# Gate-logit products with stacked high and low weight halves, folded by a constant matrix, and an earlier start for the input row statistics

A Trainium2 kernel in raw Bass, reviewed for correctness before it was run.

## The reference

~~~python
import jax, jax.numpy as jnp
from jax import lax
import numpy as np
D_MODEL = 2048
BATCH = 1
SEQ = 512
DEPTH = 1
N_META = 16
CHUNK = 64
N_HEADS_A = 8
HEAD_DIM_K = 128
HEAD_DIM_V = 128
QK_DIM = N_HEADS_A * HEAD_DIM_K
V_DIM = N_HEADS_A * HEAD_DIM_V
CONV_K = 4
POOL_WINDOWS = (2, 4, 8, 16)
N_POOL_GROUPS = 4
POOL_GROUP_DIM = 256
POOL_DIM = N_POOL_GROUPS * POOL_GROUP_DIM
FFN_DIM = -(-(8 * D_MODEL) // (3 * 256)) * 256
RMS_EPS = 1e-6
L2_EPS = 1e-6
IN_SIZES = (QK_DIM, QK_DIM, V_DIM, V_DIM, N_HEADS_A, N_HEADS_A, POOL_DIM, D_MODEL, D_MODEL)
IN_DIM = QK_DIM * 2 + V_DIM * 2 + N_HEADS_A * 2 + POOL_DIM + D_MODEL * 2
kernel_name = 'hybrid_gated_deltanet_multiscale_pool_block'
def rms_norm(x, w):
    xf = x.astype(jnp.float32)
    y = xf * lax.rsqrt(jnp.mean(xf * xf, axis=-1, keepdims=True) + RMS_EPS)
    return (y * w.astype(jnp.float32)).astype(x.dtype)
def l2_norm(x):
    return x * lax.rsqrt(jnp.sum(x * x, axis=-1, keepdims=True) + L2_EPS)
def causal_dwconv(x, w):
    return lax.conv_general_dilated(
        x, w.astype(x.dtype)[:, None, :], window_strides=(1,), padding=[(CONV_K - 1, 0)],
        dimension_numbers=('NWC', 'WIO', 'NWC'), feature_group_count=x.shape[-1])
def gated_delta_rule_chunked(q, k, v, beta, g):
    B, T, H, DK = q.shape
    DV = v.shape[-1]
    N = T // CHUNK
    def to_chunks(a):
        return a.reshape(B, N, CHUNK, H, a.shape[-1]).transpose(0, 1, 3, 2, 4)
    qc = to_chunks(q * (DK ** -0.5))
    kc = to_chunks(k)
    vc = to_chunks(v)
    bc = beta.reshape(B, N, CHUNK, H).transpose(0, 1, 3, 2)
    gc = jnp.cumsum(g.reshape(B, N, CHUNK, H).transpose(0, 1, 3, 2), axis=-1)
    incl = jnp.tril(jnp.ones((CHUNK, CHUNK), dtype=bool))
    strict = jnp.tril(jnp.ones((CHUNK, CHUNK), dtype=bool), k=-1)
    diff = gc[..., :, None] - gc[..., None, :]
    decay = jnp.exp(jnp.where(incl, diff, -jnp.inf))
    kb = kc * bc[..., None]
    a_mat = jnp.where(strict, jnp.einsum('bnhid,bnhjd->bnhij', kb, kc) * decay, 0.0)
    eye = jnp.broadcast_to(jnp.eye(CHUNK, dtype=jnp.float32), a_mat.shape)
    t_mat = lax.linalg.triangular_solve(a_mat, eye, left_side=True, lower=True, unit_diagonal=True)
    u = jnp.einsum('bnhij,bnhjd->bnhid', t_mat, vc * bc[..., None])
    w = jnp.einsum('bnhij,bnhjd->bnhid', t_mat, kb * jnp.exp(gc)[..., None])
    qk = jnp.einsum('bnhid,bnhjd->bnhij', qc, kc) * decay
    q_dec = qc * jnp.exp(gc)[..., None]
    k_dec = kc * jnp.exp(gc[..., -1:] - gc)[..., None]
    g_last = jnp.exp(gc[..., -1])
    def step(state, inp):
        u_n, w_n, qk_n, qd_n, kd_n, gl_n = inp
        v_new = u_n - jnp.einsum('bhcd,bhde->bhce', w_n, state)
        o_n = jnp.einsum('bhcd,bhde->bhce', qd_n, state) + jnp.einsum('bhij,bhje->bhie', qk_n, v_new)
        state = state * gl_n[..., None, None] + jnp.einsum('bhcd,bhce->bhde', kd_n, v_new)
        return state, o_n
    xs = tuple(jnp.moveaxis(a, 1, 0) for a in (u, w, qk, q_dec, k_dec, g_last))
    s0 = jnp.zeros((B, H, DK, DV), jnp.float32)
    _, o = lax.scan(step, s0, xs)
    return o.transpose(1, 0, 3, 2, 4).reshape(B, T, H, DV)
def causal_multiscale_pool(p):
    B, L, _ = p.shape
    pg = p.reshape(B, L, N_POOL_GROUPS, POOL_GROUP_DIM)
    csum = jnp.cumsum(pg, axis=1)
    t = jnp.arange(L)
    outs = []
    for gi, win in enumerate(POOL_WINDOWS):
        cg = csum[:, :, gi]
        shifted = jnp.pad(cg[:, :L - win], ((0, 0), (win, 0), (0, 0)))
        count = jnp.minimum(t + 1, win).astype(jnp.float32)[None, :, None]
        outs.append((cg - shifted) / count - pg[:, :, gi])
    return jnp.stack(outs, axis=2)
def hybrid_mixer(hn, w_in, conv_w, a_log, dt_bias, o_norm_w, w_proj_a, pool_w, pool_scale, w_proj_b, w_out):
    B, L, _ = hn.shape
    dt = hn.dtype
    split_idx = np.cumsum(IN_SIZES)[:-1].tolist()
    proj = hn @ w_in
    q, k, v, z, b_logit, a_logit, p, gate_a, gate_b = jnp.split(proj, split_idx, axis=-1)
    qkv = jax.nn.silu(causal_dwconv(jnp.concatenate([q, k, v], axis=-1), conv_w)).astype(jnp.float32)
    q, k, v = jnp.split(qkv, [QK_DIM, 2 * QK_DIM], axis=-1)
    q = l2_norm(q.reshape(B, L, N_HEADS_A, HEAD_DIM_K))
    k = l2_norm(k.reshape(B, L, N_HEADS_A, HEAD_DIM_K))
    v = v.reshape(B, L, N_HEADS_A, HEAD_DIM_V)
    beta = jax.nn.sigmoid(b_logit.astype(jnp.float32))
    g = -jnp.exp(a_log.astype(jnp.float32)) * jax.nn.softplus(
        a_logit.astype(jnp.float32) + dt_bias.astype(jnp.float32))
    pad = (-N_META) % CHUNK
    padt = lambda a: jnp.pad(a, ((0, 0), (pad, 0)) + ((0, 0),) * (a.ndim - 2))
    o = gated_delta_rule_chunked(padt(q), padt(k), padt(v), padt(beta), padt(g))[:, pad:]
    zf = z.astype(jnp.float32).reshape(B, L, N_HEADS_A, HEAD_DIM_V)
    o = o * lax.rsqrt(jnp.mean(o * o, axis=-1, keepdims=True) + RMS_EPS) * o_norm_w.astype(jnp.float32) * jax.nn.silu(zf)
    y_a = o.reshape(B, L, V_DIM).astype(dt) @ w_proj_a
    pooled = causal_multiscale_pool(p.astype(jnp.float32))
    zb = jnp.einsum('blgc,gcd->blgd', pooled, pool_w.astype(jnp.float32)).reshape(B, L, POOL_DIM)
    zb = zb * pool_scale.astype(jnp.float32)
    y_b = zb.astype(dt) @ w_proj_b
    merged = jax.nn.sigmoid(gate_a) * y_a + jax.nn.sigmoid(gate_b) * y_b
    return merged @ w_out
def swiglu_ffn(hn, w_gate, w_up, w_down):
    return (jax.nn.silu(hn @ w_gate) * (hn @ w_up)) @ w_down
def setup_inputs(seed: int = 0) -> dict:
    key = jax.random.key(seed)
    ks = jax.random.split(key, 20)
    f32 = jnp.float32
    nrm = lambda k, shape, scale: jax.random.normal(k, shape, f32) * scale
    gain = lambda k, shape: 1.0 + 0.02 * jax.random.normal(k, shape, f32)
    dt_init = jnp.exp(jax.random.uniform(ks[5], (DEPTH, N_HEADS_A), f32, np.log(1e-3), np.log(1e-1)))
    return {
        'x': nrm(ks[0], (BATCH, SEQ, D_MODEL), 1.0),
        'meta_tokens': nrm(ks[1], (N_META, D_MODEL), 1.0),
        'norm_mix_w': gain(ks[2], (DEPTH, D_MODEL)),
        'w_in': nrm(ks[3], (DEPTH, D_MODEL, IN_DIM), D_MODEL ** -0.5),
        'conv_w': nrm(ks[4], (DEPTH, CONV_K, 2 * QK_DIM + V_DIM), CONV_K ** -0.5),
        'a_log': jnp.log(jax.random.uniform(ks[6], (DEPTH, N_HEADS_A), f32, 1.0, 16.0)),
        'dt_bias': dt_init + jnp.log(-jnp.expm1(-dt_init)),
        'o_norm_w': gain(ks[7], (DEPTH, HEAD_DIM_V)),
        'w_proj_a': nrm(ks[8], (DEPTH, V_DIM, D_MODEL), V_DIM ** -0.5),
        'pool_w': nrm(ks[9], (DEPTH, N_POOL_GROUPS, POOL_GROUP_DIM, POOL_GROUP_DIM), POOL_GROUP_DIM ** -0.5),
        'pool_scale': gain(ks[10], (DEPTH, POOL_DIM)),
        'w_proj_b': nrm(ks[11], (DEPTH, POOL_DIM, D_MODEL), POOL_DIM ** -0.5),
        'w_out': nrm(ks[12], (DEPTH, D_MODEL, D_MODEL), D_MODEL ** -0.5),
        'norm_ffn_w': gain(ks[13], (DEPTH, D_MODEL)),
        'w_ffn_gate': nrm(ks[14], (DEPTH, D_MODEL, FFN_DIM), D_MODEL ** -0.5),
        'w_ffn_up': nrm(ks[15], (DEPTH, D_MODEL, FFN_DIM), D_MODEL ** -0.5),
        'w_ffn_down': nrm(ks[16], (DEPTH, FFN_DIM, D_MODEL), FFN_DIM ** -0.5),
        'norm_final_w': gain(ks[17], (D_MODEL,)),
    }
def reference(x, meta_tokens, norm_mix_w, w_in, conv_w, a_log, dt_bias, o_norm_w, w_proj_a, pool_w,
              pool_scale, w_proj_b, w_out, norm_ffn_w, w_ffn_gate, w_ffn_up, w_ffn_down, norm_final_w):
    B = x.shape[0]
    meta = jnp.broadcast_to(meta_tokens.astype(x.dtype)[None], (B, N_META, D_MODEL))
    h = jnp.concatenate([meta, x], axis=1)
    for l in range(DEPTH):
        h = h + hybrid_mixer(rms_norm(h, norm_mix_w[l]), w_in[l], conv_w[l], a_log[l], dt_bias[l], o_norm_w[l],
                             w_proj_a[l], pool_w[l], pool_scale[l], w_proj_b[l], w_out[l])
        h = h + swiglu_ffn(rms_norm(h, norm_ffn_w[l]), w_ffn_gate[l], w_ffn_up[l], w_ffn_down[l])
    h = rms_norm(h, norm_final_w)
    return h[:, N_META:]
_drawn_inputs = setup_inputs
def setup_inputs(seed=0):
    import zlib
    import numpy as np
    out = dict(_drawn_inputs(seed))
    spreads = {}
    factors = {'norm_mix_w': 3.821,
     'o_norm_w': 27.66,
     'pool_scale': 22.708,
     'norm_ffn_w': 14.935,
     'norm_final_w': 7.997}
    for name, (base, spread) in spreads.items():
        noise = np.random.default_rng([zlib.crc32(name.encode()), seed]).standard_normal(out[name].shape)
        drawn = base * np.exp(spread * noise) if base else spread * noise
        out[name] = __import__('jax').numpy.asarray(drawn.astype(out[name].dtype))
    for name, factor in factors.items():
        out[name] = (out[name] * factor).astype(out[name].dtype)
    return out
~~~

## The kernel before

This version passed the check below.

Parts that the change does not touch are left out, as marked.

~~~python
from contextlib import ExitStack
import numpy as np
import concourse.bass as bass
from concourse import mybir
from concourse.alu_op_type import AluOpType as ALU
F32 = mybir.dt.float32
F32R = mybir.dt.float32r
ACT = mybir.ActivationFunctionType
AX = mybir.AxisListType
P = 128
META = 16
SEQ = 512
TOK = META + SEQ
HALF = TOK // 2
D = 2048
KT = D // P
HEADS = 8
QT, K_T, VT = 0, HEADS, 2 * HEADS
CONV = 4
POOL_GROUPS = 4
FFN = 5632
RMS_EPS = 1e-6
L2_EPS = 1e-6
NEG = -1e30
COL_K = HEADS * P
COL_Z = 3 * HEADS * P
COL_AB = COL_Z + HEADS * P
COL_P = COL_AB + 2 * HEADS
COL_GATES = COL_P + POOL_GROUPS * 2 * P
SLOTS = 4
CHUNK = 1024
UNIT = 256
BLOCK = 512
N_A = 3 * HEADS * P // UNIT
N_KV = 2 * HEADS * P // UNIT
N_BESIDE = 2
N_POOL = HEADS * P // UNIT
N_Z = HEADS * P // UNIT
N_GATES = 2 * D // UNIT
N_MERGE = D // UNIT
N_OUT = D // BLOCK
N_FFN = FFN // BLOCK
TT = SEQ // P
CH = SEQ // P
GH = 4
LEVELS = 7
META_LEVELS = 4
N_CONSTS = 19 + 6 * LEVELS
STEPS = 24
BODY_CHUNKS = N_GATES * 4 // CH
PIECE = 24 * BODY_CHUNKS // (2 * STEPS)
FREE = dict(a_copied=2, conv_done=2, qkv_ready=2, gate_freed=2, gates_stored=16, o_stored=1, p_copied=2,
            z_silu=2, z_y=2, z_lo=2, ya_gated=2, yb_gated=2, merged_sum=2, h1_ready=TT, h2_ready=TT,
            silu_ready=2, act_y=2, act_lo=2)
G_A = 0
G_GATES = G_A + N_A * 4
G_P = G_GATES + N_GATES * 4
G_Z = G_P + N_POOL * 4
G_MERGE = G_Z + N_Z * 4
G_OUT = G_MERGE + N_MERGE * 4
G_FFN = G_OUT + N_OUT * 8
G_END = G_FFN + N_FFN * 24
SEMAPHORES = """
rows_landed ab_landed small_landed poolw_landed scalew_landed
consts_built rows_turned vectors_ready vectors_more
x_squared x_rms_a x_rms x_diag x_turned x_weighted x_hi x_lo x_lo_v
h_squared h_summed
# ... lines 68 to 87 left out
def hybrid_block(nc, x, meta_tokens, norm_mix_w, w_in, conv_w, a_log, dt_bias, o_norm_w, w_proj_a, pool_w,
                 pool_scale, w_proj_b, w_out, norm_ffn_w, w_ffn_gate, w_ffn_up, w_ffn_down, norm_final_w, out):
    ctx = ExitStack()
    with ctx:
        S = {n: ctx.enter_context(nc.semaphore(n)) for n in SEMAPHORES}
        landed = [ctx.enter_context(nc.semaphore(f"weights_landed{i}")) for i in range(SLOTS)]
        x_landed = [ctx.enter_context(nc.semaphore(f"x_landed{i}")) for i in range(TT + 1)]
        gates_dram = nc.dram_tensor("gates_dram", [2 * D, SEQ], F32).ap()
# ... lines 96 to 132 left out
        B = [place(f"gdn{i}", [P, GH, P]) for i in range(14)]
        top[0] = tmp_at + 16 * SEQ * 4
        ext_at = top[0]
        gate_out = place("gate_out", [P, 2, SEQ])
        spare = place("spare", [P, 2, SEQ])
        poolw_at = top[0]
        top[0] += POOL_GROUPS * 2 * UNIT * 4
        XB = (B[3], B[13])
        mask_buf = (B[2], B[9])
        kept = B[10]
        xt = [place(f"xt{i}", [P, D], at=qkv_at + i * D * 4) for i in range(TT + 1)]
        x_junk = place("x_junk", [P, D], at=qkv_at + (TT + 1) * D * 4)
        rows_a = place("rows_a", [CONV * 3 * HEADS, P], at=qkv_at + (TT + 2) * D * 4)
        rows_b = place("rows_b", [2 * KT + HEADS + 1, P], at=qkv_at + (TT + 2) * D * 4 + 512)
        xy = [place(f"xy{i}", [P, 4, P], at=tmp_at + i * 2048) for i in range(4)]
        diag = [place(f"diag{i}", [P, P], at=ext_at + 4608 + 512 * i) for i in range(TT + 1)]
        conv_in = [place(f"conv_in{i}", [P, TOK + CONV - 1], at=tmp_at + 20480 + i * 2176) for i in range(2)]
        conv_acc = [place(f"conv_acc{i}", [P, TOK], at=tmp_at + 20480 + (2 + i) * 2176) for i in range(2)]
        ab_raw = place("ab_raw", [P, KT, 2 * HEADS], at=ext_at)
        ab_h = place("ab_h", [P, KT, 2 * HEADS], F32R, at=ext_at + 1024)
        ab_l = place("ab_l", [P, KT, 2 * HEADS], F32R, at=ext_at + 2048)
        lg = place("lg", [P, CH + 1, 2 * HEADS], at=ext_at + 3072)
        ab_t = [place(f"ab_t{i}", [P, CH + 1, HEADS], at=ext_at + 3392 + 192 * i) for i in range(4)]
        alog_b = place("alog_b", [P, HEADS], at=ext_at + 4224)
        dtb_b = place("dtb_b", [P, HEADS], at=ext_at + 4288)
        ab_cm = place("ab_cm", [2 * HEADS, SEQ], at=tmp_at)
        ab_cm_meta = place("ab_cm_meta", [2 * HEADS, HEADS, META], at=tmp_at + 2048)
        keep = place("keep", [P, LEVELS, P], at=poolw_at)
        strict = place("strict", [P, P], at=poolw_at + LEVELS * P * 4)
        meta_upper = place("meta_upper", [P, P], at=tmp_at + 29184)
        meta_block = place("meta_block", [P, P], at=tmp_at + 29184 + 512)
        meta_neg = place("meta_neg", [P, P], at=tmp_at + 29184 + 1024)
        meta_sel = place("meta_sel", [P, HEADS], at=tmp_at + 29184 + 1536)
        meta_u = place("meta_u", [P, HEADS, P], at=ext_at + 4096)
        (m_k, m_v, m_square, m_decay, m_kd, m_beta_v, m_x, m_t, m_nt, m_tt) = (B[i // 4][:, i % 4, :] for i in range(10))
        m_level, m_masks = B[3], B[4]
        o_hi = place("o_hi", [P, HEADS, SEQ], F32R, at=tmp_at)
        o_lo = place("o_lo", [P, HEADS, SEQ], F32R, at=tmp_at + HEADS * SEQ * 4)
        p_in = place("p_in", [P, HEADS, TOK], at=kv_at)
        pooled = place("pooled", [P, HEADS, SEQ], at=v_at)
        zt = place("zt", [P, 2, SEQ], at=ext_at)
        zy = place("zy", [P, 2, SEQ], at=ext_at + 4096)
        zb_hi = place("zb_hi", [P, HEADS, SEQ], F32R, at=kv_at)
        zb_lo = place("zb_lo", [P, HEADS, SEQ], F32R, at=v_at)
        poolw = place("poolw", [P, POOL_GROUPS, 2, UNIT], at=poolw_at)
# ... lines 178 to 196 left out
        PS = ctx.enter_context(nc.psum_tensor("psum", [P, 8, 512], F32))
# ... lines 198 to 245 left out
        def _(sp):
            def load_x(u, src, rows):
                sp.dma_start(xt[u][0:rows, :], src).then_inc(x_landed[u], 16)
            def load(g, g_static, src, k):
                if not (isinstance(g, int) and g < SLOTS):
                    sp.wait_ge(S["lo_ready"], g - (SLOTS - 1))
                s = slot(g_static)
                sp.dma_start(raw[s][:].rearrange("p (k n) -> p k n", k=k), src).then_inc(landed[s], 16)
            for name, count in FREE.items():
                sp.sem_inc(S[name], count)
# ... lines 256 to 264 left out
            for c in range(4):
                load(c, c, w_in_v[:, 4 * c:4 * c + 4, COL_K:COL_K + UNIT], 4)
            sp.dma_start(ab_raw[:, :, :], w_in_v[:, :, COL_AB:COL_AB + 2 * HEADS]).then_inc(S["ab_landed"], 16)
            sp.dma_start(alog_b[:, :], a_log[0].partition_broadcast(P)).then_inc(S["small_landed"], 16)
            sp.dma_start(dtb_b[:, :], dt_bias[0].partition_broadcast(P)).then_inc(S["small_landed"], 16)
# ... lines 270 to 276 left out
            with sp.Fori(0, N_POOL) as u:
                for c in range(4):
                    load(G_P + 4 * u + c, c, w_in_v[:, 4 * c:4 * c + 4, bass.ds(COL_P + UNIT * u, UNIT)], 4)
            sp.wait_ge(S["state_ready"], 2 * CH + 1)
            sp.dma_start(poolw[:, :, :, :], pool_w[0].rearrange("g (k p) d -> p g k d", p=P)).then_inc(S["poolw_landed"], 16)
            with sp.Fori(0, N_Z) as u:
# ... lines 283 to 285 left out
            def merge_unit(u, first):
# ... lines 287 to 294 left out
                sp.dma_start(gate_a[:, :, :], gates_v[:, bass.ds(2 * u, 2), :]).then_inc(S["gate_a_landed"], 16)
                sp.dma_start(gate_b[:, :, :], gates_v[:, bass.ds(KT + 2 * u, 2), :]).then_inc(S["gate_b_landed"], 16)
            merge_unit(0, True)
            with sp.Fori(1, N_MERGE) as u:
# ... lines 299 to 330 left out
            sp.dma_start(scalew[:, :], norm_final_w.partition_broadcast(P)).then_inc(S["scalew_landed"], 16)
            for t in range(TT):
                for i in range(2):
                    cols = slice(D // 2 * i, D // 2 * (i + 1))
                    sp.wait_ge(S["f_scaled"], 2 * t + i + 1)
                    sp.dma_start(out_v[:, t, cols], ot[t][:, cols]).then_inc(S["out_stored"], 16)
            sp.wait_ge(S["out_stored"], 16 * 2 * TT)
        @block.gpsimd
        def _(pool):
            built = [0]
            def const(ins):
                built[0] += 1
                ins.then_inc(S["consts_built"], 1)
                pool.wait_ge(S["consts_built"], built[0])
            const(pool.memset(ident[:], 0.0))
            const(pool.affine_select(out=ident[:], in_=ident[:], compare_op=ALU.not_equal, fill=1.0, base=0,
                                     pattern=[[-1, P]], channel_multiplier=1))
            const(pool.memset(minus_half[:], -0.5))
            def rms_of(u, rows, total, ready, count):
                pool.wait_ge(S[ready], count)
                pool.tensor_scalar(rms_a[0:rows, u:u + 1], total, 1.0 / D, RMS_EPS, ALU.mult, ALU.add) \
                    .then_inc(S["x_rms_a"], 1)
                pool.wait_ge(S["x_rms_a"], u + 1)
                pool.tensor_tensor(rms[0:rows, u:u + 1], rms_a[0:rows, u:u + 1], minus_half[0:rows, 0:1], ALU.pow) \
                    .then_inc(S["x_rms"], 1)
            def lo_quads(u, ybuf, cols, n):
                for q in range(2):
                    pool.wait_ge(S["x_hi"], 4 * u + q + 1)
                    pool.tensor_tensor(hn_lo[:, 4 * q:4 * q + 4, cols], ybuf[q][:, :, 0:n],
                                       hn_hi[:, 4 * q:4 * q + 4, cols].bitcast(F32), ALU.subtract) \
                        .then_inc(S["x_lo"], 1)
            def rms_of_x(u):
                rows = META if u == 0 else P
                rms_of(u, rows, ssq[0:rows, u:u + 1], "x_squared", u + 1)
            rms_of_x(0)
            rms_of_x(1)
            for u in range(TT + 1):
                if 2 <= u + 1 <= TT:
                    rms_of_x(u + 1)
                lo_quads(u, xy, x_tokens(u), META if u == 0 else P)
            const(pool.memset(ones[:], 1.0))
            const(pool.affine_select(out=upper[:], in_=ones[:], compare_op=ALU.is_ge, fill=0.0, base=0,
                                     pattern=[[1, P]], channel_multiplier=-1))
            const(pool.memset(cap[:], 0.0))
            const(pool.affine_select(out=cap[:], in_=cap[:], compare_op=ALU.is_ge, fill=NEG, base=0,
                                     pattern=[[1, P]], channel_multiplier=-1))
            for masks, first, row in ((levels, 0, 1), (keep, 1, 0)):
                const(pool.memset(masks[:], 0.0))
                for l in range(LEVELS):
                    s = 1 << l
                    n = P // (2 * s)
                    m = masks[:, l, :].rearrange("p (n w) -> p n w", w=2 * s)
                    const(pool.memset(m[:, :, s * first:s * (first + 1)], 1.0))
                    const(pool.affine_select(out=m, in_=m, compare_op=ALU.is_ge, fill=0.0, base=-s * row,
                                             pattern=[[-2 * s, n], [0, 2 * s]], channel_multiplier=1))
                    const(pool.affine_select(out=m, in_=m, compare_op=ALU.is_ge, fill=0.0, base=s * (row + 1) - 1,
                                             pattern=[[2 * s, n], [0, 2 * s]], channel_multiplier=-1))
# ... lines 388 to 422 left out
            def gdn_pool(n, hf, following):
# ... lines 424 to 434 left out
                def level_mask(l):
                    if l == 1:
                        pool.wait_ge(S["pt_ready"], v + 1)
                    elif l >= 2:
                        pool.wait_ge(S["x_ready"], LEVELS * v + l - 1)
                    pool.tensor_tensor(mask_buf[l % 2][:], over_heads(levels[:, l, :]), heads_of(beta_k), ALU.mult) \
                        .then_inc(S["mask_ready"], 1)
# ... lines 442 to 445 left out
                for l in range(LEVELS):
                    pool.wait_ge(S["z_ready"], (LEVELS + 1) * v + l + 1)
                    pool.tensor_tensor(kept[:], B[11][:], over_heads(keep[:, l, :]), ALU.mult).then_inc(S["z_kept"], 1)
                    if l + 2 < LEVELS:
# ... lines 450 to 460 left out
            gdn_pool(CH - 1, 1, None)
            pool.wait_ge(S["state_ready"], 2 * CH + 1)
            step = [0]
            def chained(ins):
# ... lines 465 to 496 left out
        def _(act):
            def split(g, g_static):
                s = slot(g_static)
                if isinstance(g, int):
                    act.wait_ge(landed[s], 16 * (g // SLOTS + 1))
                    if g >= SLOTS:
                        act.wait_ge(S["chunk_used"], g - (SLOTS - 1))
                else:
                    act.wait_ge(landed[s], 4 * (g - g_static % SLOTS) + 16)
                    act.wait_ge(S["chunk_used"], g - (SLOTS - 1))
                act.activation(whi[s][:], raw[s][:], ACT.Copy).then_inc(S["hi_ready"], 1)
            def square_tile(u):
                rows = META if u == 0 else P
                act.wait_ge(x_landed[u], 16)
                if u > 0:
                    act.wait_ge(S["x_squared"], u)
                act.activation(x_junk[0:rows, :], xt[u][0:rows, :], ACT.Square, accum_out=ssq[0:rows, u:u + 1]) \
                    .then_inc(S["x_squared"], 1)
            def hi_quads(u, ybuf, cols, n):
                for q in range(4):
                    act.wait_ge(S["x_weighted"], 4 * u + q + 1)
                    act.activation(hn_hi[:, 4 * q:4 * q + 4, cols], ybuf[q][:, :, 0:n], ACT.Copy).then_inc(S["x_hi"], 1)
            square_tile(0)
            square_tile(1)
            act.wait_ge(S["rows_turned"], 1)
            act.activation(vec_a[:], PS[:, 0, 0:CONV * 3 * HEADS], ACT.Copy).then_inc(S["vectors_ready"], 1)
            act.activation(vec_b[:], PS[:, 1, 0:2 * KT + HEADS + 1], ACT.Copy).then_inc(S["vectors_ready"], 1)
            for u in range(TT + 1):
                if 2 <= u + 1 <= TT:
                    square_tile(u + 1)
                hi_quads(u, xy, x_tokens(u), META if u == 0 else P)
                if u >= 2:
                    split(u - 2, u - 2)
            split(SLOTS - 1, SLOTS - 1)
            act.wait_ge(S["ab_landed"], 16)
            act.activation(ab_h[:], ab_raw[:], ACT.Copy).then_inc(S["ab_hi"], 1)
            def a_unit(u, q, beside=lambda c: None):
                for c in range(4):
                    beside(c)
                    if c == 3:
                        for m in range(2):
                            act.wait_ge(*unit_tile(m, "a_done", u, G_A + 4 * u + 3))
                            act.wait_ge(S["conv_done"], FREE["conv_done"] + 2 * u + m - 1)
                            act.activation(conv_in[m][:, CONV - 1:CONV - 1 + TOK].rearrange("p (a b) -> p a b", a=2),
                                           PS[:, 2 * m:2 * m + 2, 0:HALF], ACT.Copy).then_inc(S["a_copied"], 1)
                    split(G_A + 4 * u + c + 4, c)
                for m in range(2):
                    act.wait_ge(S["conv_done"], FREE["conv_done"] + 2 * u + m + 1)
                    act.activation(tile_of(qkv, first_tile(u, q) + m), conv_acc[m][:], ACT.Silu).then_inc(S["qkv_ready"], 1)
            a_unit(0, False)
            act.wait_ge(S["logits_copied"], 1)
            act.activation(b_all[:], lg[:, :, 0:HEADS], ACT.Sigmoid).then_inc(S["ab_act"], 1)
            act.wait_ge(S["small_landed"], 32)
            act.activation(alog_b[:], alog_b[:], ACT.Exp).then_inc(S["ab_act"], 1)
# ... lines 551 to 558 left out
            def meta_act():
# ... lines 560 to 567 left out
                for i in range(2):
                    act.activation(state[:, 4 * i:4 * i + 4, :], bank(4 + i), ACT.Copy).then_inc(S["meta_act"], 1)
                yield
            meta_steps = meta_act()
# ... lines 572 to 574 left out
            def gdn_act(n, hf):
# ... lines 576 to 597 left out
                yield
                act.wait_ge(S["x_ready"], LEVELS * v + 1)
                act.activation(B[1][:], bank(0), ACT.Copy).then_inc(S["v_copied"], 1)
                for _ in range(14):
                    yield
                act.wait_ge(S["vn_product"], v + 1)
                act.activation(B[10][:], bank(3), ACT.Copy).then_inc(S["vn_ready"], 1)
                yield
                act.wait_ge(S["o_ready"], v + 1)
# ... lines 607 to 611 left out
                act.wait_ge(S["o_turned"], v + 1)
                act.activation(qkv[:, h0:h0 + GH, bass.ds(META + P * n, P)], bank(2), ACT.Copy).then_inc(S["o_stored"], 1)
                yield
            def gate_unit(n, u):
# ... lines 616 to 634 left out
            with act.Fori(0, N_POOL) as u:
                for c in range(4):
                    if c == 3:
                        for m in range(2):
                            act.wait_ge(*unit_tile(m, "p_done", u, G_P + 4 * u + 3))
                            act.activation(p_in[:, bass.ds(2 * u + m, 1), :].rearrange("p o (a b) -> p (o a) b", a=2),
                                           PS[:, 4 + 2 * m:6 + 2 * m, 0:HALF], ACT.Copy).then_inc(S["p_copied"], 1)
                    split(G_P + 4 * u + c + 4, c)
            act.wait_ge(S["gates_stored"], FREE["gates_stored"] + 16 * N_GATES)
            def z_unit(u, beside):
                for c in range(4):
                    beside(c)
                    if c == 3:
# ... lines 648 to 651 left out
                        for m in range(2):
                            act.wait_ge(S["z_y"], FREE["z_y"] + 2 * u + m + 1)
                            act.activation(tile_of(o_hi, 2 * u + m), zy[:, m, :], ACT.Copy).then_inc(S["z_hi"], 1)
                    split(G_Z + 4 * u + c + 4, c)
            def zb_tiles(c):
                for i in range(2 * c, 2 * c + 2):
                    act.wait_ge(S["zb_y"], i + 1)
                    act.activation(zb_hi[:, i, :], zb_y[i % 2], ACT.Copy).then_inc(S["zb_hi"], 1)
            with act.Fori(0, N_Z - 1) as u:
                z_unit(u, lambda c: None)
            z_unit(N_Z - 1, zb_tiles)
            with act.Fori(0, N_MERGE) as u:
                for c in range(4):
                    if c == 3:
                        for m in range(2):
                            act.wait_ge(S["merged_sum"], FREE["merged_sum"] + 2 * u + m + 1)
                            act.activation(mg_hi[:, bass.ds(2 * u + m, 1), :].rearrange("p o t -> p (o t)"),
                                           mg[:, m, :], ACT.Copy, scale=0.5).then_inc(S["merged_hi"], 1)
                    split(G_MERGE + 4 * u + c + 4, c)
            with act.Fori(0, N_OUT - 1) as u:
# ... lines 672 to 729 left out
        def _(dve):
            def split(g, g_static):
                s = slot(g_static)
                dve.wait_ge(S["hi_ready"], g + 1)
                dve.tensor_tensor(wlo[s][:], raw[s][:], whi[s][:].bitcast(F32), ALU.subtract).then_inc(S["lo_ready"], 1)
            def diagonal(u, rows=P):
                dve.wait_ge(S["x_rms"], u + 1)
                dve.tensor_scalar(diag[u % (TT + 1)][0:rows, 0:rows], ident[0:rows, 0:rows], rms[0:rows, u:u + 1], None,
                                  ALU.mult).then_inc(S["x_diag"], 1)
            def weight_quads(u, ybuf, w, cols, n):
# ... lines 740 to 746 left out
                for q in range(2, 4):
                    dve.wait_ge(S["x_hi"], 4 * u + q + 1)
                    dve.tensor_tensor(hn_lo[:, 4 * q:4 * q + 4, cols], ybuf[q][:, :, 0:n],
                                      hn_hi[:, 4 * q:4 * q + 4, cols].bitcast(F32), ALU.subtract) \
                        .then_inc(S["x_lo_v"], 1)
            for m in range(2):
                dve.memset(conv_in[m][:, 0:CONV - 1], 0.0).then_inc(S["vectors_more"], 1)
            diagonal(0, META)
            diagonal(1)
            dve.wait_ge(S["vectors_ready"], 2)
            for u in range(TT + 1):
                if 2 <= u + 1 <= TT:
                    diagonal(u + 1)
                weight_quads(u, xy, nmix, x_tokens(u), META if u == 0 else P)
                if u >= 2:
                    split(u - 2, u - 2)
            split(SLOTS - 1, SLOTS - 1)
            dve.wait_ge(S["ab_hi"], 1)
            dve.tensor_tensor(ab_l[:], ab_raw[:], ab_h[:].bitcast(F32), ALU.subtract).then_inc(S["ab_lo"], 1)
            dve.wait_ge(S["ab_product"], 1)
            dve.tensor_copy(ab_cm_meta[:], PS[0:2 * HEADS, 4, 0:META].unsqueeze(1).broadcast_to([2 * HEADS, HEADS, META])) \
                .then_inc(S["ab_copied"], 1)
            dve.tensor_copy(ab_cm[:, 0:HALF - META], PS[0:2 * HEADS, 4, META:HALF]).then_inc(S["ab_copied"], 1)
            dve.tensor_copy(ab_cm[:, HALF - META:], PS[0:2 * HEADS, 5, 0:HALF]).then_inc(S["ab_copied"], 1)
            dve.wait_ge(S["vectors_more"], 2)
            def a_unit(u, q, beside=lambda c: None):
                for c in range(4):
                    beside(c)
                    if c == 3:
                        for m in range(2):
                            dve.wait_ge(S["a_copied"], FREE["a_copied"] + 2 * u + m + 1)
                            dve.wait_ge(S["qkv_ready"], FREE["qkv_ready"] + 2 * u + m - 1)
                            r = 2 * u + m
                            for j in range(CONV):
                                column = 3 * HEADS * j + first_tile(u, q) + m
                                tap = vec_a[:, column:column + 1] if isinstance(u, int) else vec_a[:, bass.ds(column, 1)]
                                src = conv_in[m][:, j:j + TOK]
                                if j == 0:
                                    ins = dve.tensor_scalar(conv_acc[m][:], src, tap, None, ALU.mult)
                                else:
                                    dve.wait_ge(S["conv_step"], 3 * r + j)
                                    ins = dve.scalar_tensor_tensor(conv_acc[m][:], src, tap, conv_acc[m][:],
# ... lines 789 to 812 left out
            def meta_dve():
                count = [0]
                def meta(ins):
                    count[0] += 1
                    ins.then_inc(S["meta_vec"], 1)
                    dve.wait_ge(S["meta_vec"], count[0])
                dve.wait_ge(S["consts_built"], N_CONSTS)
                dve.wait_ge(S["ab_vec"], 4)
                meta(dve.tensor_tensor(m_sel8, g_all[:, 0, :], meta_sel[:], ALU.mult))
# ... lines 822 to 862 left out
            def gdn_dve(n, hf):
# ... lines 864 to 907 left out
                dve.wait_ge(S["z_masked"], v + 1)
                dve.tensor_tensor(B[11][:], B[11][:], over_heads(ident[:]), ALU.add).then_inc(S["z_ready"], 1)
                dve.wait_ge(S["n_turned"], v + 1)
                dve.wait_ge(S["mask_ready"], LEVELS * v + 1)
                dve.tensor_tensor(XB[0][:], bank(0), mask_buf[0][:], ALU.mult).then_inc(S["x_ready"], 1)
                yield
                for l in range(LEVELS):
                    if l < LEVELS - 1:
                        dve.wait_ge(S["v_copied"], v + 1)
                        dve.wait_ge(S["vx_product"], (LEVELS - 1) * v + l + 1)
                        v_even = blocks_of(B[1][:], l, 0)
                        dve.tensor_tensor(v_even, v_even, blocks_of(bank(2), l, 0), ALU.subtract).then_inc(S["v_ready"], 1)
                        dve.wait_ge(S["v_ready"], (LEVELS - 1) * v + l + 1)
                        dve.wait_ge(S["mask_ready"], LEVELS * v + l + 2)
                        if l >= 1:
                            dve.wait_ge(S["z_product"], LEVELS * v + l)
                        dve.tensor_tensor(XB[(l + 1) % 2][:], B[1][:], mask_buf[(l + 1) % 2][:], ALU.mult) \
                            .then_inc(S["x_ready"], 1)
                        yield
                    dve.wait_ge(S["z_kept"], LEVELS * v + l + 1)
                    dve.wait_ge(S["z_product"], LEVELS * v + l + 1)
                    dve.tensor_tensor(B[11][:], kept[:], bank(1), ALU.subtract).then_inc(S["z_ready"], 1)
                    yield
                yield
# ... lines 932 to 962 left out
            def z_unit(u, beside):
                for c in range(4):
                    beside(c)
                    if c == 3:
# ... lines 967 to 973 left out
                        for m in range(2):
                            dve.wait_ge(S["z_hi"], 2 * u + m + 1)
                            dve.tensor_tensor(tile_of(o_lo, 2 * u + m), zy[:, m, :],
                                              tile_of(o_hi, 2 * u + m).bitcast(F32), ALU.subtract).then_inc(S["z_lo"], 1)
                    split(G_Z + 4 * u + c + 4, c)
            def zb_tiles(c):
# ... lines 980 to 991 left out
            with dve.Fori(0, N_MERGE) as u:
                for c in range(4):
# ... lines 994 to 999 left out
                    if c == 3:
# ... lines 1001 to 1006 left out
                        for m in range(2):
                            dve.wait_ge(S["merged_hi"], 2 * u + m + 1)
                            one = bass.ds(2 * u + m, 1)
                            dve.scalar_tensor_tensor(mg_lo[:, one, :].rearrange("p o t -> p (o t)"), mg[:, m, :], 0.5,
                                                     mg_hi[:, one, :].rearrange("p o t -> p (o t)").bitcast(F32),
                                                     ALU.mult, ALU.subtract).then_inc(S["merged_lo"], 1)
                    split(G_MERGE + 4 * u + c + 4, c)
            def add_residual(u, t):
# ... lines 1015 to 1097 left out
        def _(pe):
            def turn_quads(u, src, rows):
                pe.wait_ge(S["x_diag"], u + 1)
                for q in range(4):
# ... lines 1102 to 1111 left out
            def first_unit(g, halves, outs, done, last_tiles, beside=lambda c: None, between=lambda: None):
                for i in range(2):
# ... lines 1114 to 1116 left out
                    for c in range(4):
# ... lines 1118 to 1132 left out
                        else:
                            beside(c)
            def chunk_products(g, g_static, j, n_chunks, moving, outs, done, freed, used=True):
                s = slot(g_static)
                pe.wait_ge(S["lo_ready"], g + 1)
# ... lines 1138 to 1157 left out
            def token_chunk(g, g_static, k0, n_k, lhs_of, banks, done, freed):
# ... lines 1159 to 1172 left out
                ins.then_inc(S["chunk_used"], 1)
            pe.wait_ge(S["consts_built"], 2)
            pe.wait_ge(S["rows_landed"], 80)
            na, nb = CONV * 3 * HEADS, 2 * KT + HEADS + 1
            pe.transpose(PS[:, 0, 0:na], rows_a[:, :], ident[0:na, 0:na])
            pe.transpose(PS[:, 1, 0:nb], rows_b[:, :], ident[0:nb, 0:nb]).then_inc(S["rows_turned"], 1)
            turn_quads(0, xt[0], META)
            for t in range(TT - 1):
                turn_quads(t + 1, xt[t + 1], P)
            pe.wait_ge(S["vectors_ready"], 2)
            def hn_halves(kt):
                return tuple([b[:, kt, HALF * i:HALF * (i + 1)] for i in range(2)] for b in (hn_hi, hn_lo))
            def hn_real(kt):
                return [hn_hi[:, kt, META:]], [hn_lo[:, kt, META:]]
            def half_banks(m):
                return [PS[:, 2 * m + i, 0:HALF] for i in range(2)]
            def ab_products():
                pe.wait_ge(S["ab_lo"], 1)
                for k in range(KT):
                    hi, lo = hn_halves(k)
                    for j, (w, mv) in enumerate(((ab_h, hi), (ab_h, lo), (ab_l, hi))):
                        for i in range(2):
                            ins = pe.matmul(PS[0:2 * HEADS, 4 + i, 0:HALF], w[:, k, :], mv[i], start=k == 0 and j == 0,
                                            stop=k == KT - 1 and j == 2)
                ins.then_inc(S["ab_product"], 1)
            first_unit(G_A, hn_halves, half_banks, "a_done", (2, TT),
                       lambda c: turn_quads(TT, xt[TT], P) if c == 0 else None, ab_products)
            pe.wait_ge(S["ab_copied"], 3)
            pe.transpose(PS[:, 6, 0:2 * HEADS], ab_cm_meta[:].rearrange("p h t -> p (h t)"), ident[0:2 * HEADS, 0:2 * HEADS])
            for t in range(1, CH + 1):
                ins = pe.transpose(PS[:, 6, 2 * HEADS * t:2 * HEADS * (t + 1)], ab_cm[:, P * (t - 1):P * t],
                                   ident[0:2 * HEADS, 0:2 * HEADS])
            ins.then_inc(S["ab_done"], 1)
            def a_chunk(u, c):
                return chunk_products(G_A + 4 * u + c, c, c, 4, hn_halves, half_banks, "a_done",
                                      lambda m: pe.wait_ge(S["a_copied"], FREE["a_copied"] + 2 * u + m - 1))
            with pe.Fori(1, N_A - N_BESIDE) as u:
                for c in range(4):
                    run(a_chunk(u, c))
            def meta_pe():
                pe.wait_ge(S["meta_staged"], 2)
                pe.transpose(PS[:, 7, 0:P], m_k, ident[:]).then_inc(S["meta_pe"], 1)
                pe.transpose(PS[:, 4, 0:P], m_v, ident[:])
                pe.matmul(PS[:, 6, 0:P], m_k, m_k, start=True, stop=True).then_inc(S["meta_pe"], 1)
                yield
                pe.wait_ge(S["meta_vec"], 2)
                pe.matmul(PS[:, 5, 0:P], m_g.broadcast_to([P, P]), meta_upper[:], start=True, stop=True)
                pe.matmul(PS[:, 5, P:P + 1], meta_upper[:], m_g, start=True, stop=True)
                pe.matmul(PS[:, 5, P + 1:P + 2], meta_block[:], m_g, start=True, stop=True).then_inc(S["meta_pe"], 1)
                yield
                pe.wait_ge(S["meta_pool"], 2)
                pe.transpose(PS[:, 6, 0:P], m_level[:, 0, :], ident[:]).then_inc(S["meta_pe"], 1)
                yield
                pe.wait_ge(S["meta_vec"], 17)
                pe.transpose(PS[:, 7, 0:P], m_x, ident[:]).then_inc(S["meta_pe"], 1)
                yield
                for l in range(1, META_LEVELS):
                    pe.wait_ge(S["meta_pool"], l + 2)
                    pe.wait_ge(S["meta_vec"], 15 + 3 * l)
                    pe.matmul(PS[:, 6, 0:P], m_level[:, l, :], m_t, start=True, stop=True).then_inc(S["meta_pe"], 1)
                    yield
                    pe.wait_ge(S["meta_vec"], 17 + 3 * l)
                    pe.matmul(PS[:, 4, 0:P], m_tt, m_x, start=True, stop=True).then_inc(S["meta_pe"], 1)
                    pe.matmul(PS[:, 7, 0:P], m_x, m_tt, start=True, stop=True).then_inc(S["meta_pe"], 1)
                    yield
                pe.wait_ge(S["meta_vec"], 16 + 3 * META_LEVELS)
                pe.matmul(PS[:, 6, 0:P], m_tt, m_beta_v, start=True, stop=True).then_inc(S["meta_pe"], 1)
                yield
                pe.wait_ge(S["meta_vec"], 17 + 3 * META_LEVELS)
# ... lines 1242 to 1252 left out
            def gdn_pe(n, hf):
# ... lines 1254 to 1268 left out
                pe.matmul(PS[:, 4, 0:8], upper[:], gcur[hf], start=True, stop=True)
                pe.matmul(PS[:, 4, 8:16], ones[:], gcur[hf], start=True, stop=True).then_inc(S["gates_summed"], 1)
                yield
                pe.wait_ge(S["g_differenced"], v + 1)
# ... lines 1273 to 1293 left out
                for l in range(LEVELS):
                    x = XB[l % 2]
                    pe.wait_ge(S["x_ready"], LEVELS * v + l + 1)
                    pe.wait_ge(S["z_ready"], (LEVELS + 1) * v + l + 1)
                    if l < LEVELS - 1:
                        for i in range(GH):
# ... lines 1300 to 1306 left out
                    yield
                pe.wait_ge(S["z_ready"], (LEVELS + 1) * (v + 1))
                pe.wait_ge(S["rhs_ready"], GH * v + GH)
                pe.wait_ge(S["pt_ready"], v + 1)
# ... lines 1311 to 1353 left out
            def z_unit(u):
                for c in range(4):
                    run(chunk_products(G_Z + 4 * u + c, c, c, 4, hn_real, lambda m: [PS[:, m, :]],
                                       "z_done", lambda m: pe.wait_ge(S["z_silu"], FREE["z_silu"] + 2 * u + m - 1)))
            pe.wait_ge(S["o_stored"], FREE["o_stored"] + 2 * CH)
            pe.wait_ge(S["state_ready"], 2 * CH + 1)
            with pe.Fori(0, N_Z - 1) as u:
                z_unit(u)
# ... lines 1362 to 1441 left out
_INS = ["x", "meta_tokens", "norm_mix_w", "w_in", "conv_w", "a_log", "dt_bias", "o_norm_w", "w_proj_a", "pool_w",
        "pool_scale", "w_proj_b", "w_out", "norm_ffn_w", "w_ffn_gate", "w_ffn_up", "w_ffn_down", "norm_final_w"]
def kernel(**inputs):
# ... lines 1445 to 1448 left out
    for name in _INS:
        a = np.ascontiguousarray(inputs[name])
        arrays[f"in_{name}"] = a
        args.append(nc.dram_tensor(f"in_{name}", a.shape, mybir.dt.from_np(a.dtype), kind="ExternalInput").ap())
    res = nc.dram_tensor("result", (1, SEQ, D), F32, kind="ExternalOutput").ap()
# ... lines 1454 to 1456 left out
~~~

## The change

The logits for beta and the decay were made with three float32r products per k-tile: high×high, high×low and low×high. The two weight halves now lie side by side as one 32-column stationary operand, so two products per k-tile and half give all four terms. A small constant matrix `both`, two identities stacked, then adds the two row groups in the matmul that also turns the logits token-major. Apart from that, the squares and root-mean-square factors of the input tiles run one tile further ahead.

~~~diff
--- before.py
+++ after.py
@@ -44,9 +44,9 @@
 CH = SEQ // P
 GH = 4
 LEVELS = 7
 META_LEVELS = 4
-N_CONSTS = 19 + 6 * LEVELS
+N_CONSTS = 20 + 6 * LEVELS
 STEPS = 24
 BODY_CHUNKS = N_GATES * 4 // CH
 PIECE = 24 * BODY_CHUNKS // (2 * STEPS)
 FREE = dict(a_copied=2, conv_done=2, qkv_ready=2, gate_freed=2, gates_stored=16, o_stored=1, p_copied=2,
@@ -148,16 +148,17 @@
         diag = [place(f"diag{i}", [P, P], at=ext_at + 4608 + 512 * i) for i in range(TT + 1)]
         conv_in = [place(f"conv_in{i}", [P, TOK + CONV - 1], at=tmp_at + 20480 + i * 2176) for i in range(2)]
         conv_acc = [place(f"conv_acc{i}", [P, TOK], at=tmp_at + 20480 + (2 + i) * 2176) for i in range(2)]
         ab_raw = place("ab_raw", [P, KT, 2 * HEADS], at=ext_at)
-        ab_h = place("ab_h", [P, KT, 2 * HEADS], F32R, at=ext_at + 1024)
-        ab_l = place("ab_l", [P, KT, 2 * HEADS], F32R, at=ext_at + 2048)
+        ab_hl = place("ab_hl", [P, KT, 2, 2 * HEADS], F32R, at=ext_at + 1024)
+        ab_h, ab_l = ab_hl[:, :, 0, :], ab_hl[:, :, 1, :]
         lg = place("lg", [P, CH + 1, 2 * HEADS], at=ext_at + 3072)
         ab_t = [place(f"ab_t{i}", [P, CH + 1, HEADS], at=ext_at + 3392 + 192 * i) for i in range(4)]
         alog_b = place("alog_b", [P, HEADS], at=ext_at + 4224)
         dtb_b = place("dtb_b", [P, HEADS], at=ext_at + 4288)
-        ab_cm = place("ab_cm", [2 * HEADS, SEQ], at=tmp_at)
-        ab_cm_meta = place("ab_cm_meta", [2 * HEADS, HEADS, META], at=tmp_at + 2048)
+        ab_cm = place("ab_cm", [4 * HEADS, SEQ], at=tmp_at)
+        ab_cm_meta = place("ab_cm_meta", [4 * HEADS, HEADS, META], at=tmp_at + 2048)
+        both = place("both", [4 * HEADS, 2 * HEADS], at=poolw_at + (LEVELS + 1) * P * 4)
         keep = place("keep", [P, LEVELS, P], at=poolw_at)
         strict = place("strict", [P, P], at=poolw_at + LEVELS * P * 4)
         meta_upper = place("meta_upper", [P, P], at=tmp_at + 29184)
         meta_block = place("meta_block", [P, P], at=tmp_at + 29184 + 512)
@@ -345,8 +346,10 @@
             const(pool.memset(ident[:], 0.0))
             const(pool.affine_select(out=ident[:], in_=ident[:], compare_op=ALU.not_equal, fill=1.0, base=0,
                                      pattern=[[-1, P]], channel_multiplier=1))
             const(pool.memset(minus_half[:], -0.5))
+            const(pool.tensor_tensor(both[:], ident[0:4 * HEADS, 0:2 * HEADS], ident[0:4 * HEADS, 2 * HEADS:4 * HEADS],
+                                     ALU.add))
             def rms_of(u, rows, total, ready, count):
                 pool.wait_ge(S[ready], count)
                 pool.tensor_scalar(rms_a[0:rows, u:u + 1], total, 1.0 / D, RMS_EPS, ALU.mult, ALU.add) \
                     .then_inc(S["x_rms_a"], 1)
@@ -361,13 +364,13 @@
                         .then_inc(S["x_lo"], 1)
             def rms_of_x(u):
                 rows = META if u == 0 else P
                 rms_of(u, rows, ssq[0:rows, u:u + 1], "x_squared", u + 1)
-            rms_of_x(0)
-            rms_of_x(1)
+            for u in range(3):
+                rms_of_x(u)
             for u in range(TT + 1):
-                if 2 <= u + 1 <= TT:
-                    rms_of_x(u + 1)
+                if 3 <= u + 2 <= TT:
+                    rms_of_x(u + 2)
                 lo_quads(u, xy, x_tokens(u), META if u == 0 else P)
             const(pool.memset(ones[:], 1.0))
             const(pool.affine_select(out=upper[:], in_=ones[:], compare_op=ALU.is_ge, fill=0.0, base=0,
                                      pattern=[[1, P]], channel_multiplier=-1))
@@ -515,22 +518,22 @@
             def hi_quads(u, ybuf, cols, n):
                 for q in range(4):
                     act.wait_ge(S["x_weighted"], 4 * u + q + 1)
                     act.activation(hn_hi[:, 4 * q:4 * q + 4, cols], ybuf[q][:, :, 0:n], ACT.Copy).then_inc(S["x_hi"], 1)
-            square_tile(0)
-            square_tile(1)
+            for u in range(3):
+                square_tile(u)
             act.wait_ge(S["rows_turned"], 1)
             act.activation(vec_a[:], PS[:, 0, 0:CONV * 3 * HEADS], ACT.Copy).then_inc(S["vectors_ready"], 1)
             act.activation(vec_b[:], PS[:, 1, 0:2 * KT + HEADS + 1], ACT.Copy).then_inc(S["vectors_ready"], 1)
             for u in range(TT + 1):
-                if 2 <= u + 1 <= TT:
-                    square_tile(u + 1)
+                if 3 <= u + 2 <= TT:
+                    square_tile(u + 2)
                 hi_quads(u, xy, x_tokens(u), META if u == 0 else P)
                 if u >= 2:
                     split(u - 2, u - 2)
             split(SLOTS - 1, SLOTS - 1)
             act.wait_ge(S["ab_landed"], 16)
-            act.activation(ab_h[:], ab_raw[:], ACT.Copy).then_inc(S["ab_hi"], 1)
+            act.activation(ab_h, ab_raw[:], ACT.Copy).then_inc(S["ab_hi"], 1)
             def a_unit(u, q, beside=lambda c: None):
                 for c in range(4):
                     beside(c)
                     if c == 3:
@@ -761,14 +764,14 @@
                 if u >= 2:
                     split(u - 2, u - 2)
             split(SLOTS - 1, SLOTS - 1)
             dve.wait_ge(S["ab_hi"], 1)
-            dve.tensor_tensor(ab_l[:], ab_raw[:], ab_h[:].bitcast(F32), ALU.subtract).then_inc(S["ab_lo"], 1)
+            dve.tensor_tensor(ab_l, ab_raw[:], ab_h.bitcast(F32), ALU.subtract).then_inc(S["ab_lo"], 1)
             dve.wait_ge(S["ab_product"], 1)
-            dve.tensor_copy(ab_cm_meta[:], PS[0:2 * HEADS, 4, 0:META].unsqueeze(1).broadcast_to([2 * HEADS, HEADS, META])) \
+            dve.tensor_copy(ab_cm_meta[:], PS[0:4 * HEADS, 4, 0:META].unsqueeze(1).broadcast_to([4 * HEADS, HEADS, META])) \
                 .then_inc(S["ab_copied"], 1)
-            dve.tensor_copy(ab_cm[:, 0:HALF - META], PS[0:2 * HEADS, 4, META:HALF]).then_inc(S["ab_copied"], 1)
-            dve.tensor_copy(ab_cm[:, HALF - META:], PS[0:2 * HEADS, 5, 0:HALF]).then_inc(S["ab_copied"], 1)
+            dve.tensor_copy(ab_cm[:, 0:HALF - META], PS[0:4 * HEADS, 4, META:HALF]).then_inc(S["ab_copied"], 1)
+            dve.tensor_copy(ab_cm[:, HALF - META:], PS[0:4 * HEADS, 5, 0:HALF]).then_inc(S["ab_copied"], 1)
             dve.wait_ge(S["vectors_more"], 2)
             def a_unit(u, q, beside=lambda c: None):
                 for c in range(4):
                     beside(c)
@@ -1189,20 +1192,21 @@
             def ab_products():
                 pe.wait_ge(S["ab_lo"], 1)
                 for k in range(KT):
                     hi, lo = hn_halves(k)
-                    for j, (w, mv) in enumerate(((ab_h, hi), (ab_h, lo), (ab_l, hi))):
+                    w = ab_hl[:, k, :, :].rearrange("p a c -> p (a c)")
+                    for j, mv in enumerate((hi, lo)):
                         for i in range(2):
-                            ins = pe.matmul(PS[0:2 * HEADS, 4 + i, 0:HALF], w[:, k, :], mv[i], start=k == 0 and j == 0,
-                                            stop=k == KT - 1 and j == 2)
+                            ins = pe.matmul(PS[0:4 * HEADS, 4 + i, 0:HALF], w, mv[i], start=k == 0 and j == 0,
+                                            stop=k == KT - 1 and j == 1)
                 ins.then_inc(S["ab_product"], 1)
             first_unit(G_A, hn_halves, half_banks, "a_done", (2, TT),
                        lambda c: turn_quads(TT, xt[TT], P) if c == 0 else None, ab_products)
             pe.wait_ge(S["ab_copied"], 3)
-            pe.transpose(PS[:, 6, 0:2 * HEADS], ab_cm_meta[:].rearrange("p h t -> p (h t)"), ident[0:2 * HEADS, 0:2 * HEADS])
-            for t in range(1, CH + 1):
-                ins = pe.transpose(PS[:, 6, 2 * HEADS * t:2 * HEADS * (t + 1)], ab_cm[:, P * (t - 1):P * t],
-                                   ident[0:2 * HEADS, 0:2 * HEADS])
+            pe.wait_ge(S["consts_built"], 4)
+            for t in range(CH + 1):
+                src = ab_cm_meta[:].rearrange("p h t -> p (h t)") if t == 0 else ab_cm[:, P * (t - 1):P * t]
+                ins = pe.matmul(PS[:, 6, 2 * HEADS * t:2 * HEADS * (t + 1)], src, both[:], start=True, stop=True)
             ins.then_inc(S["ab_done"], 1)
             def a_chunk(u, c):
                 return chunk_products(G_A + 4 * u + c, c, c, 4, hn_halves, half_banks, "a_done",
                                       lambda m: pe.wait_ge(S["a_copied"], FREE["a_copied"] + 2 * u + m - 1))
~~~

## The check

The check is the build for the chip, then a run in the instruction-level simulator with its race detector on. The run must end, and the outputs must be finite and agree with the reference within bounds. The ways it can end:

A. it passes
B. a data race: two accesses to the same memory (SBUF, PSUM or DRAM) that nothing orders, a PSUM bank conflict among them
C. a semaphore race: a wait that different increments can meet, or an increment or clear that is not ordered with a wait and can change what the wait sees
D. deadlock or hang: instructions wait on each other for ever, whether the build finds the cycle, the simulator stops, or the run times out
E. NaN or inf turns up in an output or on the way
F. wrong values: finite, but they differ from the reference by more than the check allows
G. a read of memory that was never written or still holds another tile's data, or an access out of bounds
H. the build refuses the kernel: no space, an operand or instruction that the hardware rules do not allow, or a check of the builder such as low-precision accumulation
I. the chip stops the program with an error

## The review, before the run

**Stacked weights.** `ab_hl` is `[P, 16, 2, 16]` in float32r, 2048 bytes at `ext_at + 1024`. It ends at `ext_at + 3072`, where `lg` starts, so it fills exactly the old `ab_h` and `ab_l` bytes.
- ACT writes `ab_h` and raises `ab_hi`. DVE waits for it, reads `ab_h`, writes `ab_l` and raises `ab_lo`. PE waits `ab_lo`, which also covers ACT's write.
- The halves interleave in memory, but the two writes are ordered, so even a coarse overlap test finds no race.
- `ab_hl[:, k, :, :].rearrange("p a c -> p (a c)")` is a contiguous run of 32. Both writers emit float32r.

**Accumulation.** Each of banks 4 and 5 holds one group. It starts at `k == 0 and j == 0` and stops at `k == KT - 1 and j == 1`, which is the last pass of the new two-entry loop. Outputs are 32 partitions × 264 columns, within one bank and one quadrant. Rows 0–15 hold the high-weight terms and rows 16–31 the low-weight terms. The low×low term, dropped before, is now included, which cannot hurt accuracy.

**Evacuation.** The three DVE copies read 32 partitions after `ab_product` and still raise `ab_copied` three times. Columns 0:248 and 248:512 cover `ab_cm`, and `ab_cm_meta` is full, so no unwritten row reaches the next matmul. `ab_cm` and `ab_cm_meta` alias `xy[0]` and `xy[1]`. The `xy` accesses span partitions 0–31 for every tile, so the ordering that held for 16 rows holds for 32.

**Fold.** `both[p, c]` is `ident[p, c] + ident[p, c + 16]`, which is 1 at p = c and at p = c + 16. With `src` `[32, 128]` stationary, the output `[128, 16]` is the sum of the two row groups, token-major, as `lg` expects. All operands are fp32, as in the existing `upper`/`gcur` matmuls. The five `start=True` groups share bank 6 on disjoint columns. Per the Trainium skill's PSUM page, a starting matmul clears written-bits and leaves data, and none of these groups accumulates again. `meta_pe` already does this in bank 5.

**Constant count.** `ident` takes two increments, `minus_half` the third, `both` the fourth. PE waits `consts_built` at 4 before the fold. Pool waits after every constant, so the count is unambiguous. One constant was added and `N_CONSTS` rose from 61 to 62, so DVE's wait for all constants still covers the last one. PE's earlier wait for 2 still means `ident`.

**Placement of `both`.** `keep` takes 3584 bytes and `strict` 512, so `both` starts at `poolw_at + 4096` and uses 64 bytes of the 8192. The `poolw` load overwrites it only after `state_ready` reaches `2 * CH + 1`, far downstream of `ab_done`. An unseen `place` at that offset is the one thing that could spoil it. This deserves the least trust, together with any unseen numeric wait on `consts_built`.

**Earlier statistics.** ACT squares tiles 0, 1, 2, then 3 at u = 1 and 4 at u = 2. Pool follows the same order. Each of the five tiles is done once, and semaphore values remain u + 1.
- Deadlock: Pool's `rms_of_x(3)` waits for ACT's square 3, which follows `hi_quads(0)`. That needs DVE's `weight_quads(0)`, then PE's turn, then `diagonal(0)`, which needs only rms 0. `weight_quads(1)` can need Pool's `lo_quads(0)`, which precedes `rms_of_x(3)`. There is no cycle.
- Square 2 now precedes the vector copies. It needs only an input load into a tile of its own.
- `x_junk` reuse is ordered by `act.wait_ge(S["x_squared"], u)`. `ssq` and `rms` have a column per tile, and `diag` has `TT + 1` buffers.

**Build.** `ab_h.bitcast(F32)` on a strided access pattern matches the existing `hn_hi[...]` use. Pool touches no PSUM, and both of its inputs start at partition 0.

Chances: A 91%, B 2%, C 1%, D 1%, E 0.5%, F 1.5%, G 1%, H 2%, I 0%.

Forecast: A

## The result

The version passed the check.

## An earlier try

An earlier version of this change read memory that it had not written, or went out of bounds:

~~~text
RuntimeError: Attempt to read data for sbuf tensor both_127 (id: 84) accessed memory that's potentially conflicting with
  - xy1_104 (line 102, 
~~~

From that version to this one:

~~~diff
--- before.py
+++ after.py
@@ -151,19 +151,19 @@
         ab_raw = place("ab_raw", [P, KT, 2 * HEADS], at=ext_at)
         ab_hl = place("ab_hl", [P, KT, 2, 2 * HEADS], F32R, at=ext_at + 1024)
         ab_h, ab_l = ab_hl[:, :, 0, :], ab_hl[:, :, 1, :]
         lg = place("lg", [P, CH + 1, 2 * HEADS], at=ext_at + 3072)
         ab_t = [place(f"ab_t{i}", [P, CH + 1, HEADS], at=ext_at + 3392 + 192 * i) for i in range(4)]
         alog_b = place("alog_b", [P, HEADS], at=ext_at + 4224)
         dtb_b = place("dtb_b", [P, HEADS], at=ext_at + 4288)
         ab_cm = place("ab_cm", [4 * HEADS, SEQ], at=tmp_at)
         ab_cm_meta = place("ab_cm_meta", [4 * HEADS, HEADS, META], at=tmp_at + 2048)
-        both = place("both", [4 * HEADS, 2 * HEADS], at=tmp_at + 2048 + 512)
+        both = place("both", [4 * HEADS, 2 * HEADS], at=poolw_at + (LEVELS + 1) * P * 4)
         keep = place("keep", [P, LEVELS, P], at=poolw_at)
         strict = place("strict", [P, P], at=poolw_at + LEVELS * P * 4)
         meta_upper = place("meta_upper", [P, P], at=tmp_at + 29184)
         meta_block = place("meta_block", [P, P], at=tmp_at + 29184 + 512)
         meta_neg = place("meta_neg", [P, P], at=tmp_at + 29184 + 1024)
         meta_sel = place("meta_sel", [P, HEADS], at=tmp_at + 29184 + 1536)
         meta_u = place("meta_u", [P, HEADS, P], at=ext_at + 4096)
         (m_k, m_v, m_square, m_decay, m_kd, m_beta_v, m_x, m_t, m_nt, m_tt) = (B[i // 4][:, i % 4, :] for i in range(10))
         m_level, m_masks = B[3], B[4]
~~~

## Which parts matter

Each of these was run through the same check:

- the change without its part at lines 48 to 48 (from `N_CONSTS = 19 + 6 * LEVELS`) of the kernel before: was refused by the build ("AssertionError:  /   line 1458, in kernel: hybrid_block(nc, *args, res) /   line 339, in hybrid_block: @block.gpsimd")
- the change without its part at lines 532 to 770 (from `act.activation(ab_h[:], ab_raw[:], ACT.Copy).then_inc(S["ab_hi"], 1)`) of the kernel before: was refused by the build ("AssertionError: tensor_copy partition size mismatch: AP[0] has 32 partitions, AP[1] has 16 partitions /   line 1458, in kernel: hybrid_block(nc, *args, res) /   line 732, in hybrid_block: @block.vector")
- the change without its part at lines 1193 to 1204 (from `for j, (w, mv) in enumerate(((ab_h, hi), (ab_h, lo), (ab_l, hi))):`) of the kernel before: was refused by the build ("AssertionError: matmul contraction dimension (K) mismatch: lhsT has 32, rhs has 16 /   line 1457, in kernel: hybrid_block(nc, *args, res) /   line 1100, in hybrid_block: @block.tensor")

## Why

The version passed, so the orders below held in the simulator. The earlier try settles one of them, and the three runs with a part left out settle how shapes and counts are guarded.

**Where `both` lies.** This is the place that did break. The earlier try had `at=tmp_at + 2048 + 512`. `ab_cm_meta` takes 8 × 16 × 4 = 512 bytes from `tmp_at + 2048`, so `both` sat directly behind it and did not touch it. But `xy[1]` covers `tmp_at + 2048` to `tmp_at + 4096`. `both` is Pool's fourth constant, built before any input tile is normalised. It is read only in the fold, after every tile has gone through `xy`. The simulator refused that read and named `xy1`.

The bytes were free when `both` was written and again when it was read, but not in between. `ab_cm_meta` can share the first 512 bytes of `xy[1]` because it is written after `ab_product`, when `xy` is finished.

The new place is `poolw_at + (LEVELS + 1) * P * 4`, which is `poolw_at + 4096`. `keep` ends at 3584 and `strict` at 4096, so 64 bytes follow both. The next known writer is the `poolw` load behind `sp.wait_ge(S["state_ready"], 2 * CH + 1)`, long after the fold.

**The constant's order and count.** Pool waits after each constant. Increments 1 and 2 are `ident`, 3 is `minus_half`, 4 is `both`, so `pe.wait_ge(S["consts_built"], 4)` means exactly that. The older wait for 2 still means `ident`, because the new constant came after it.

Leaving `N_CONSTS` at the old value was refused by an assertion reported under `@block.gpsimd`. The asserting line is not printed. Without such a guard, `dve.wait_ge(S["consts_built"], N_CONSTS)` would have passed one constant early; that is not run.

PE's wait for 4 also looks covered by a longer chain. Pool issues its first `x_rms` after waiting for constant 4, DVE's `diagonal` waits for `x_rms`, and PE's `turn_quads` waits for `x_diag`. Dropping the wait is not run.

**Sixteen rows become thirty-two.** `ab_hl` fills the 2048 bytes of the old pair. PE waits for `ab_lo`, which follows `ab_hi`. Leaving out the part at lines 532 to 770 was refused at a DVE copy with 32 partitions against 16. Leaving out the PE part was refused with contraction 32 against 16, which fits the old transpose against `ident[0:2 * HEADS, 0:2 * HEADS]`. A partial port of the row count therefore cannot reach the simulator in those two forms.

**The sum itself.** `both` is 1 at rows c and c + 16 of column c, so the fold adds the two row groups while turning them. `stop=k == KT - 1 and j == 1` follows the loop down to two entries. Keeping the old `j == 2` would have left no product marked as the last; its effect is not run. The matching outputs show only that the values are within bounds. How much the extra low×low term helps is not shown.

**Statistics one tile earlier.** ACT and Pool use the same order, 0 to 2 before the loop, then 3 at u = 1 and 4 at u = 2, so counts stay u + 1. `rms_of_x(3)` on Pool stands after `lo_quads(0)` and waits for ACT's square 3, which stands after `hi_quads(0)`. Neither of those needs tile 3. This part was not run alone, nor left out alone.

The evidence does not settle whether anything became faster.

## On a chip

No run on a chip is shown, so float32r rounding on silicon and any gain in time stay open. That five starting matmuls may share bank 6 on disjoint columns rests on the Trainium skill's PSUM page, which reports for trn2 that such a matmul clears written-bits and leaves the data.

## The review in hindsight

The review was right, and the deciding step was the placement of `both`: "`both` starts at `poolw_at + 4096` and uses 64 bytes of the 8192", followed by the name of the next writer and what holds it back. It also called this the place that "deserves the least trust", and the earlier try failed at exactly this choice.

The `N_CONSTS` count of 61 to 62 was also worth doing. The build turned out to assert it, which the printed code did not show. The same holds for the row counts, where the builder refuses mismatched shapes.

One step could have gone further. The review treats PE's wait for constant 4 as what orders the fold after `both`, although the `x_rms` to `x_diag` chain appears to do so already. That does not change the forecast.

## What to carry to other kernels

When a constant is placed by hand in shared scratch, check every other buffer over those bytes for the whole span from the constant's write to its last read. Being disjoint from the nearest neighbour is not enough: in the earlier try `both` cleared `ab_cm_meta` and landed inside `xy[1]`. A buffer written late may share bytes that a constant written early may not. When a constant joins a counted sequence, recount each numeric wait on that semaphore.
